# A change to a kernel

A Trainium2 kernel in Tile. Each change is traced through the code before it is run; then its result is given, and at the end why.

## The inputs

From the reference program:

~~~python
D_MODEL = 1024
BATCH = 1
SEQ = 128
DEPTH = 2
DEC_BATCH = 1
DEC_SEQ = 512
PAST_LEN = 128
GRID_W = 64
N_HEADS_A = 4
HEAD_DIM_A = 64
V_DIM_A = 2 * HEAD_DIM_A
QK_WIDTH = N_HEADS_A * 2 * HEAD_DIM_A
WIDTH_A = N_HEADS_A * V_DIM_A
N_GROUPS_B = 4
CHUNK = 128
GROUP_DIM_B = 128
WIDTH_B = N_GROUPS_B * GROUP_DIM_B
IN_WIDTH_0 = 2 * QK_WIDTH + WIDTH_A + 2 * WIDTH_B
MIX_WIDTH_0 = WIDTH_A + WIDTH_B
WIDTH_C = D_MODEL
CONV_W = 3
D_FF = 4 * D_MODEL
ROPE_BASE = 10000.0
ROPE_PAIRS = HEAD_DIM_A // 4
LN_EPS = 1e-5
Q_BLOCK = 128
ALPHA = (2 * DEPTH) ** 0.25
BETA = (8 * DEPTH) ** -0.25
LAMBDA_INIT_0 = 0.8 - 0.6 * math.exp(-0.3 * 0)
kernel_name = 'hybrid_diffattn_sgu_shortconv_deepnorm_step'
_drawn_inputs = setup_inputs
def setup_inputs(seed: int = 0) -> dict:
    key = jax.random.key(seed)
    ks = iter(jax.random.split(key, 64))
    f = jnp.float32
    d = D_MODEL
    def nrm(shape, scale):
        return jax.random.normal(next(ks), shape, f) * scale
    return {
        'x_prompt': nrm((BATCH, SEQ, d), 1.0),
        'x_sample': nrm((DEC_BATCH, DEC_SEQ, d), 1.0),
        'cache_k0': nrm((DEC_BATCH, PAST_LEN, N_HEADS_A, 2, HEAD_DIM_A), 1.0),
        'cache_v0': nrm((DEC_BATCH, PAST_LEN, N_HEADS_A, V_DIM_A), 1.0),
        'c': nrm((DEC_BATCH, d), 1.0),
        'c_ctx': nrm((d,), 1.0),
        'w_mod0': nrm((d, 6 * d), d ** -0.5),
        'b_mod0': nrm((6 * d,), 0.02),
        'w_in0': nrm((d, IN_WIDTH_0), d ** -0.5),
        'lambda_q1_0': nrm((HEAD_DIM_A,), 0.1),
        'lambda_k1_0': nrm((HEAD_DIM_A,), 0.1),
        'lambda_q2_0': nrm((HEAD_DIM_A,), 0.1),
        'lambda_k2_0': nrm((HEAD_DIM_A,), 0.1),
        'subln_g0': 1.0 + nrm((V_DIM_A,), 0.02),
        'sgu_w0': nrm((N_GROUPS_B, CHUNK, CHUNK), CHUNK ** -0.5),
        'sgu_b0': 1.0 + nrm((N_GROUPS_B, CHUNK), 0.02),
        'w_out0': nrm((MIX_WIDTH_0, d), BETA * MIX_WIDTH_0 ** -0.5),
        'ln_mix_g0': 1.0 + nrm((d,), 0.02),
        'ln_mix_b0': nrm((d,), 0.02),
        'w_ff1_0': nrm((d, D_FF), d ** -0.5),
        'w_ff2_0': nrm((D_FF, d), BETA * D_FF ** -0.5),
        'ln_ff_g0': 1.0 + nrm((d,), 0.02),
        'ln_ff_b0': nrm((d,), 0.02),
        'w_mod1': nrm((d, 6 * d), d ** -0.5),
        'b_mod1': nrm((6 * d,), 0.02),
        'w_in1': nrm((d, 3 * WIDTH_C), d ** -0.5),
        'conv_w1': nrm((CONV_W, WIDTH_C), CONV_W ** -0.5),
        'w_out1': nrm((WIDTH_C, d), BETA * WIDTH_C ** -0.5),
        'ln_mix_g1': 1.0 + nrm((d,), 0.02),
        'ln_mix_b1': nrm((d,), 0.02),
        'w_ff1_1': nrm((d, D_FF), d ** -0.5),
        'w_ff2_1': nrm((D_FF, d), BETA * D_FF ** -0.5),
        'ln_ff_g1': 1.0 + nrm((d,), 0.02),
        'ln_ff_b1': nrm((d,), 0.02),
    }
def setup_inputs(seed=0):
    import zlib
    import numpy as np
    out = dict(_drawn_inputs(seed))
    spreads = {}
    factors = {'cache_k0': 3.418,
     'cache_v0': 3.065,
     'lambda_q1_0': 28.324,
     'lambda_k1_0': 44.278,
     'lambda_q2_0': 3.991,
     'lambda_k2_0': 64.0,
     'subln_g0': 39.679,
     'sgu_b0': 26.508,
     'ln_mix_g1': 2.713,
     'ln_mix_b1': 2.922,
     'ln_ff_g1': 7.706,
     'ln_ff_b1': 7.812}
    for name, (base, spread) in spreads.items():
        noise = np.random.default_rng([zlib.crc32(name.encode()), seed]).standard_normal(out[name].shape)
        drawn = base * np.exp(spread * noise) if base else spread * noise
        out[name] = __import__('jax').numpy.asarray(drawn.astype(out[name].dtype))
    for name, factor in factors.items():
        out[name] = (out[name] * factor).astype(out[name].dtype)
    return out
~~~

## The kernel

This version passes the check below. Parts that the changes do not touch are left out, as marked.

~~~python
from contextlib import ExitStack, nullcontext
import numpy as np
import concourse.bass as bass
import concourse.tile as tile
from concourse import mybir
F32 = mybir.dt.float32
F32R = mybir.dt.float32r
I32 = mybir.dt.int32
AF = mybir.ActivationFunctionType
ALU = mybir.AluOpType
AX = mybir.AxisListType
PSUM = bass.MemoryType.PSUM
P = 128
D = 1024
KT = D // P
NS = 512
NP = 128
T = NS + NP
HALF = 320
NH = 4
DEPTH = 2
ALPHA = (2 * DEPTH) ** 0.25
EPS = 1e-5
LAMBDA_INIT = 0.2
QK_SCALE = 0.125
SEGS = {0: [(0, HALF, 0)], 1: [(HALF, NS, 0), (NS, T, 1)]}
COLS = {0: (0, HALF), 1: (HALF, T)}
FULL = [(0, NS, 0), (NS, T, 1)]
LOOKAHEAD = 3
AHEAD = 36
WARM = (10, 10)
ORDER = ("F a1 C0 V0 b1 a2 X0 F V1 b2 F a3 F F N0 C1 M0 b3 V2 a4 "
         "b4 V3 a5 b5 F F V4 X1 F F F F C2 a6 N1 F M1 V5 b6 X2 "
         "F V6 N2 a7 b7 F F C3 F M2 V7 X3 N3 M3").split()
def build(ctx, tc, io):
    nc = tc.nc
    V, S, G = nc.vector, nc.scalar, nc.gpsimd
    const = ctx.enter_context(tc.tile_pool(name="const", bufs=1))
    hp = ctx.enter_context(tc.tile_pool(name="hp", bufs=16))
    rawp = ctx.enter_context(tc.tile_pool(name="rawp", bufs=4))
    w1p = ctx.enter_context(tc.tile_pool(name="w1p", bufs=4))
    dramp = ctx.enter_context(tc.tile_pool(name="dramp", bufs=1, space=bass.MemoryType.DRAM))
    def split(hl, src):
        S.copy(out=hl[:, 0], in_=src)
        V.tensor_tensor(out=hl[:, 1], in0=src, in1=hl[:, 0].bitcast(F32), op=ALU.subtract)
    PASSES = ((0, 0), (0, 1), (1, 0))
    def mm3(ps, lhs, rhs, first, last):
        for n, (i, j) in enumerate(PASSES):
            nc.tensor.matmul(ps, lhs(i), rhs(j), start=first and n == 0, stop=last and n == 2)
    wpools = [w1p]
    stream = {"loaded": 0, "next": 0, "w": {}, "slot": 0}
    NSTRIP = io["wall"].shape[0]
    def raw_tile():
        return rawp.tile([P, D], F32, name="raw")
    def prepare(i):
        raw = raw_tile()
        nc.sync.dma_start(out=raw, in_=io["wall"][i])
        pool = wpools[stream["slot"] % len(wpools)]
        stream["slot"] += 1
        w = pool.tile([P, 2, D], F32R, name="w")
        split(w, raw)
        stream["w"][i] = w
    def prefetch(i):
        while stream["loaded"] <= min(i, NSTRIP - 1):
            prepare(stream["loaded"])
            stream["loaded"] += 1
    def strip(ahead=True, behind=None):
        i = stream["next"]
        stream["next"] += 1
        if ahead:
            prefetch(i + LOOKAHEAD)
        with nullcontext() if behind is None else tc.issue_after(behind.ins):
            step_background()
        return stream["w"].pop(i)
    def load(name, shape, src=None, pool=const, start=nc.sync.dma_start):
        t = pool.tile(shape, F32, name=name)
        start(out=t, in_=io[name] if src is None else src)
        return t
    start_dma = []
    def in_turn():
        return tc.issue_after(start_dma[-1].ins) if start_dma else nullcontext()
    def start_load(out, in_):
        with in_turn():
            start_dma.append(nc.sync.dma_start(out=out, in_=in_))
    cT = load("cT", [P, KT, 2], start=start_load)
    sel0 = load("sel0", [P, 2], start=start_load)
    bmod = [load("bmod0", [P, 48], start=start_load), None]
    mean_h = const.tile([P, P], F32, name="mean_h")
    G.memset(mean_h, 1.0 / P)
    mean_w = const.tile([P, P], F32, name="mean_w")
    G.memset(mean_w, 1.0 / D)
    eps_t = const.tile([P, 1], F32, name="eps_t")
    G.memset(eps_t, EPS)
    cs = const.tile([P, KT, 32], F32, name="cs")
    G.memset(cs, 0.0)
    silu = S.activation(out=cs[:, :, 0:2], in_=cT, func=AF.Silu)
    with tc.issue_after(silu.ins):
        S.preload_act_table_set("natural_log_exp_and_others")
    modT = [const.tile([P, 2, 6, KT], F32, name=f"modT{i}") for i in range(2)]
    def mod_finish(views):
        for out, in0, in1, scale in views:
            if scale:
                V.scalar_tensor_tensor(out=out, in0=in0, scalar=1.0, in1=in1, op0=ALU.add, op1=ALU.add)
            else:
                V.tensor_tensor(out=out, in0=in0, in1=in1, op=ALU.add)
    def mod_section(layer, sec, ps, rows):
        for k in range(KT):
            raw = raw_tile()
            nc.sync.dma_start(out=raw, in_=io[f"wmod{layer}"][k * P:(k + 1) * P, sec * D:(sec + 1) * D])
            for j in range(4):
                nc.tensor.matmul(ps[32 * j:32 * j + 32, 0:256], cs[:, k, :], raw[:, j * 256:(j + 1) * 256],
                                 start=k == 0, stop=k == KT - 1)
            yield
        msb = rows()
        S.copy(out=msb[:, 0:256], in_=ps[:, 0:256])
        p2 = ps[:, 256:272].rearrange("p (f j i) -> p f j i", f=2, j=4)
        for f in range(2):
            nc.tensor.matmul(p2[:, f], msb[:, f * P:(f + 1) * P], sel.rearrange("p (j i) -> p j i", j=4),
                             start=True, stop=True)
        pv = p2.rearrange("p f j i -> p j f i")
# ... lines 121 to 124 left out
    def mod_products(layer, sec, rows):
        for f in range(KT):
            raw = raw_tile()
            nc.sync.dma_start(out=raw, in_=io["wmodT"][6 * layer + sec - 5, f])
            for i in range(2):
                out = raw if i == 1 else tp.tile([P, D], mybir.dt.bfloat16, name="unused", tag="acc", bufs=1)
                V.scalar_tensor_tensor(out=out, in0=raw, scalar=1.0, in1=rows[:, i], op0=ALU.mult, op1=ALU.mult,
                                       accum_out=modT[layer][:, i, sec, f:f + 1])
            yield
        mod_finish([(modT[layer][:, i, sec, :], modT[layer][:, i, sec, :],
                     bmod[layer][:, sec * KT:(sec + 1) * KT], sec in (1, 4)) for i in range(2)])
    def mod_products_of(sections, rows):
        for layer, sec in sections:
            yield from mod_products(layer, sec, rows)
    def mod_sections(sections, tile_, rows):
        for layer, sec in sections:
            yield from mod_section(layer, sec, tile_(), rows)
    background = []
    def behind(gen, rate):
        background.append([gen, rate])
    def step_background(n=None):
        while background:
            gen, rate = background[0]
            for _ in range(rate if n is None else n):
                if next(gen, "end") == "end":
                    background.pop(0)
                    break
            else:
                return
            if n is None:
                return
    def mod_load(f):
        raws = []
        for a in range(2):
            raws.append(hp.tile([P, 4, 2 * P], F32, name="mraw", tag="h"))
            start_load(raws[a], io["wstart"][f, a])
        return raws
    def mod_products_start(raws, ps):
        for a in range(2):
            for j in range(4):
                nc.tensor.matmul(ps[32 * j:32 * j + 32, 0:2 * P], cs[:, 4 * a + j, :], raws[a][:, j],
                                 start=a == 0, stop=a == 1)
    input_done = []
    def mod_finish_start(f, ps, rows):
        msb = rows()
        with nullcontext() if f == 0 else tc.issue_after(input_done[f - 1][0].ins):
            S.copy(out=msb[:, 0:2 * P], in_=ps[:, 0:2 * P])
        p2 = ps[:, 2 * P:2 * P + 4].rearrange("p (s i) -> p s i", s=2)
        for s in range(2):
            nc.tensor.matmul(p2[:, s, :], msb[:, s * P:(s + 1) * P], sel0, start=True, stop=True)
        mod_finish([(modT[0][:, :, s, f], p2[:, s, :],
                     bmod[0][:, s * KT + f:s * KT + f + 1].broadcast_to([P, 2]), s == 1) for s in range(2)])
    def modulate(hl, x, sc, sh, segs, tmp_pool, c0):
        lo, hi = segs[0][0], segs[-1][1]
        hf = tmp_pool.tile([P, hi - lo], F32, name="hf")
        for a, b, i in segs:
            S.activation(out=hf[:, a - lo:b - lo], in_=x[:, a - c0:b - c0], func=AF.Identity, scale=sc(i), bias=sh(i))
        S.copy(out=hl[:, 0, lo:hi], in_=hf)
        V.tensor_tensor(out=hl[:, 1, lo:hi], in0=hf, in1=hl[:, 0, lo:hi].bitcast(F32), op=ALU.subtract)
    def htile(name):
        return hp.tile([P, 2, T], F32R, name=name, tag="h")
    p1 = ExitStack()
    pa = ExitStack()
    ep = pa.enter_context(tc.tile_pool(name="ep", bufs=4, side="right"))
    atp = pa.enter_context(tc.tile_pool(name="atp", bufs=1, side="right"))
    p1c = p1.enter_context(tc.tile_pool(name="p1c", bufs=1))
    qkp = p1.enter_context(tc.tile_pool(name="qkp", bufs=2))
    rp = p1.enter_context(tc.tile_pool(name="rp", bufs=2))
    sp = p1.enter_context(tc.tile_pool(name="sp", bufs=4))
    p0 = ExitStack()
    mmp = p0.enter_context(tc.tile_pool(name="mm0", bufs=7, space=PSUM))
    msp = p0.enter_context(tc.tile_pool(name="msp", bufs=1, space=PSUM))
    def rows1():
        return rp.tile([P, 512], F32, name="rows", tag="s1")
    hin, xs, ms = [None] * KT, [None] * (KT // 2), [None] * KT
    def start_x(j, half):
        if xs[j] is None:
            xs[j] = hp.tile([P, 2, T], F32, name="x", tag="h")
        k = slice(0, 2) if half is None else slice(half, half + 1)
        start_load(xs[j][:, k], io["xT"][:, 2 * j + k.start:2 * j + k.stop])
    start_raw = []
    def start_strip(half=None):
        if half != 1:
            start_raw.append(raw_tile())
        c = slice(0, D) if half is None else slice(half * 512, half * 512 + 512)
        start_load(start_raw[-1][:, c], io["wall"][len(start_raw) - 1][:, c])
    def start_split(i, half=None, after=()):
        if i not in stream["w"]:
            stream["w"][i] = w1p.tile([P, 2, D], F32R, name="w")
            stream["slot"] += 1
            stream["loaded"] += 1
        w, raw = stream["w"][i], start_raw[i]
        c = slice(0, D) if half is None else slice(half * 512, half * 512 + 512)
        with ExitStack() as order:
            for ins in after:
                order.enter_context(tc.issue_after(ins.ins))
            S.copy(out=w[:, 0, c], in_=raw[:, c])
            V.tensor_tensor(out=w[:, 1, c], in0=raw[:, c], in1=w[:, 0, c].bitcast(F32), op=ALU.subtract)
    def start_mod(k):
        ms[k] = msp.tile([P, 512], F32, name="ms")
        mod_products_start(raws.pop(k), ms[k])
    def start_input(k):
        mod_finish_start(k, ms[k], rows1)
        hin[k] = htile(f"hin{k}")
        x, hf = xs[k // 2][:, k % 2], rp.tile([P, T], F32, name="hf", bufs=3)
        for a, b, i in FULL:
            sc, sh = modT[0][:, i, 1, k:k + 1], modT[0][:, i, 0, k:k + 1]
            act = S.activation(out=hin[k][:, 0, a:b], in_=x[:, a:b], func=AF.Identity, scale=sc, bias=sh)
            V.tensor_scalar(out=hf[:, a:b], in0=x[:, a:b], scalar1=sc, scalar2=sh, op0=ALU.mult, op1=ALU.add)
        low = V.tensor_tensor(out=hin[k][:, 1], in0=hf, in1=hin[k][:, 0].bitcast(F32), op=ALU.subtract)
        input_done.append((act, low))
    start_ps = {}
    def start_products(i, k, halves=(0, 1)):
        wv = stream["w"][k // 2].rearrange("p a (k i c) -> p a k i c", k=2, i=4)
        for half in halves:
            c0, c1 = COLS[half]
            if (i, half) not in start_ps:
                start_ps[i, half] = mmp.tile([P, HALF], F32, name="mm")
            mm3(start_ps[i, half], lambda a: wv[:, a, k % 2, i, :], lambda a: hin[k][:, a, c0:c1], k == 0, k == KT - 1)
    raws = {0: mod_load(0)}
    start_strip(0)
    start_x(0, 0)
    raws[1] = mod_load(1)
    start_strip(1)
    start_x(0, 1)
    with tc.manual_schedule(engines={mybir.EngineType.PE}):
        start_ps[3, 0] = mmp.tile([P, HALF], F32, name="mm")
        def keep_warm(n):
            for _ in range(n):
                nc.tensor.matmul(start_ps[3, 0][:, 0:P], mean_w, mean_w, start=True, stop=True)
        def start_next(k):
            start_mod(k)
            if k + 2 < KT:
                raws[k + 2] = mod_load(k + 2)
            if k % 2 == 0 and k + 2 < KT:
                start_strip()
                start_x(k // 2 + 1, None)
        keep_warm(WARM[0])
        start_next(0)
        start_split(0, 0)
        start_input(0)
        keep_warm(WARM[1])
        start_split(0, 1, input_done[0])
        start_next(1)
        start_products(0, 0)
        start_input(1)
        for k in range(KT):
            if k > 0:
                start_products(0, k)
            start_products(1, k)
            if k > 0 and k + 2 < KT:
                start_next(k + 2)
            start_products(2, k)
            if k == 0:
                start_next(2)
            if k + 2 < KT:
                start_input(k + 2)
            start_products(3, k, (0,))
            if k % 2 == 0 and k + 2 < KT:
                start_split(k // 2 + 1, None, input_done[k + 2])
        for k in range(KT):
            start_products(3, k, (1,))
    late = ExitStack()
    late.enter_context(in_turn())
    silu_rows = dramp.tile([2, D], F32, name="silu_rows")
    for i in range(2):
        nc.sync.dma_start(out=silu_rows[i].rearrange("(k p) -> p k", p=P), in_=cs[:, :, i])
    cosT = load("cosT", [P, NS], pool=p1c)
    sinT = load("sinT", [P, NS], pool=p1c)
    def proj_halves(w):
        wv = w.rearrange("p a (k c) -> p a k c", k=KT)
        for half in range(2):
            c0, c1 = COLS[half]
            ps = mmp.tile([P, HALF], F32, name="mm")
            for k in range(KT):
                mm3(ps, lambda i: wv[:, i, k, :], lambda i: hin[k][:, i, c0:c1], k == 0, k == KT - 1)
            yield half, c0, c1, ps
    shuf = [(j + 16) % 32 for j in range(32)]
    def qk_result(kind, h, f):
        if kind == "k":
            nc.sync.dma_start(out=io["new_k"][:, h], in_=f[:, NS:T])
    def rotary(kind, h, f):
        s1 = rp.tile([P, NS], F32, name="s1")
        V.stream_shuffle(out=s1, in_=f[:, 0:NS], mask=shuf)
        V.tensor_tensor(out=s1, in0=s1, in1=sinT, op=ALU.mult)
        V.tensor_tensor(out=f[:, 0:NS], in0=f[:, 0:NS], in1=cosT, op=ALU.mult)
        V.tensor_tensor(out=f[:, 0:NS], in0=f[:, 0:NS], in1=s1, op=ALU.add)
        if kind == "q":
            t = qkp.tile([P, 2, T], F32R, name="q")
            split(t, f)
        else:
            t = qkp.tile([P, 2, P + T], F32R, name="k")
            ck = rp.tile([P, P], F32, name="ck", bufs=1)
            nc.sync.dma_start(out=ck, in_=io["ckT"][:, h])
            split(t[:, :, 0:P], ck)
            split(t[:, :, P:P + T], f)
        return t
    vt = []
    def token_major(consume, tile_, between=None):
        for block in range(2):
            ws = [strip() for _ in range(2)]
            wv = [w.rearrange("p a (k c) -> p a k c", k=4) for w in ws]
            for t in range(T // P):
                ps = tile_([P, 256])
                for k in range(KT):
                    mm3(ps, lambda i: hin[k][:, i, t * P:(t + 1) * P], lambda i: wv[k // 4][:, i, k % 4, :],
                        k == 0, k == KT - 1)
                consume(t, block, ps)
            if block == 0 and between is not None:
                between()
    def v_consume(t, block, ps):
        cols = slice(256 * block, 256 * block + 256)
        if block == 0:
            vt.append(hp.tile([P, 2, 512], F32R, name=f"v{t}", tag="h"))
        hl = vt[t]
        if t == 4:
            f = rp.tile([P, 256], F32, name="nv", tag="s1")
            S.copy(out=f, in_=ps)
            nc.sync.dma_start(out=io["new_v"][:, cols], in_=f)
        S.copy(out=hl[:, 0, cols], in_=ps)
        V.tensor_tensor(out=hl[:, 1, cols], in0=ps, in1=hl[:, 0, cols].bitcast(F32), op=ALU.subtract)
    def softmax_pair(q, k, qc, kc, nkeys):
        e = (ep.tile([P, nkeys], F32, name="e", tag="e") if nkeys > P else ep.tile([P, P], F32, name="ec", bufs=1), ep.tile([P, nkeys], F32, name="f", tag="f", bufs=1))
        st = sp.tile([P, 2, 3], F32, name="st")
        nhalf = 2 if nkeys > 512 else 1
        n = nkeys // nhalf
        sc = scp.tile([P, 2, 2, 512], F32, name="sc")
        for b in range(nhalf):
            for m, (x, y) in enumerate(PASSES):
                for i in range(2):
                    r = slice(64 * i, 64 * i + 64)
                    nc.tensor.matmul(sc[:, i, b, 0:n], q[r, x, qc:qc + P], k[r, y, kc + b * n:kc + (b + 1) * n],
                                     start=m == 0, stop=m == 2)
        for i in range(2):
            V.tensor_reduce(out=st[:, i, 0:1], in_=sc[:, i, 0:nhalf, 0:n], axis=AX.XY, op=ALU.max)
        V.tensor_scalar(out=st[:, :, 1:2], in0=st[:, :, 0:1], scalar1=-QK_SCALE, scalar2=None, op0=ALU.mult)
        for i in range(2):
            S.activation(out=e[i].rearrange("p (b n) -> p b n", b=nhalf), in_=sc[:, i, 0:nhalf, 0:n], func=AF.Exp,
                         scale=QK_SCALE, bias=st[:, i, 1:2], accum_out=st[:, i, 2:3])
        cf = sp.tile([P, 2], F32, name="cf")
        V.reciprocal(out=cf, in_=st[:, :, 2])
        V.tensor_tensor(out=cf, in0=cf, in1=sigs, op=ALU.mult)
        S.mul(out=e[1], in_=e[1], mul=cf[:, 1:2])
        V.scalar_tensor_tensor(out=e[0], in0=e[0], scalar=cf[:, 0:1], in1=e[1], op0=ALU.mult, op1=ALU.add)
        return e[0]
    cv = None
    def softmaxes(h, pair):
        return [softmax_pair(*qk[h], (2 * pair + b) * P, 0, P + NS) for b in range(2)]
    heads = {}
    def values(h, pair, es):
        hv = slice(h * P, (h + 1) * P)
        vs = [cv] + vt[0:4]
        if pair == 0:
            heads[h] = ap.tile([P, 512], F32, name="po"), rp.tile([P, T], F32, name="hf", bufs=3)
        po, o = heads[h]
        at = atp.tile([P, 2, 5, 2 * P], F32R, name="at")
        for kts in ((0, 1), (2, 3), (4,)):
            pt = ap.tile([P, 2, 2, P], F32, name="pt")
            for n, kt in enumerate(kts):
                for b in range(2):
                    nc.tensor.transpose(pt[:, n, b, :], es[b][:, kt * P:(kt + 1) * P], ident)
            pv = pt[:, 0:len(kts)].rearrange("p n b q -> p n (b q)")
            ks = slice(kts[0], kts[-1] + 1)
            S.copy(out=at[:, 0, ks], in_=pv)
# ... lines 389 to 392 left out
        S.copy(out=o[:, qs], in_=po[:, qs])
    def context_values(h, e):
        pt = ap.tile([P, 2, 2, P], F32, name="pt")
        pp = pt[:, 0, 0, :]
        nc.tensor.transpose(pp, e, ident)
        atq = rp.tile([P, 2, P], F32R, name="atq", tag="sq", bufs=1)
        S.copy(out=atq[:, 0], in_=pp)
        V.tensor_tensor(out=atq[:, 1], in0=pp, in1=atq[:, 0].bitcast(F32), op=ALU.subtract)
        pp = pt[:, 0, 1, :]
        mm3(pp, lambda i: vt[4][:, i, h * P:(h + 1) * P], lambda i: atq[:, i, :], True, True)
        S.copy(out=heads[h][1][:, NS:T], in_=pp)
    def attention_scales(h):
        o = heads.pop(h)[1]
        mix = htile(f"mix{h}")
        r = rp.tile([P, T], F32, name="sq", tag="sq", bufs=1)
        S.activation(out=r, in_=o, func=AF.Square)
        split(mix, r)
        for c0, c1, _ in FULL:
            ss = ap.tile([P, c1 - c0], F32, name="ss", tag="pt")
            for i in range(2):
                nc.tensor.matmul(ss, mean_hr, mix[:, i, c0:c1], start=i == 0, stop=i == 1)
            S.copy(out=r[:, c0:c1], in_=ss)
        return h, o, r, mix
    def attention_norm(h, o, r, mix):
        e = rp.tile([P, T], F32, name="hf", bufs=3)
        S.activation(out=e, in_=r, func=AF.Ln, bias=epss)
        S.activation(out=e, in_=e, func=AF.Exp, scale=-0.5)
        V.scalar_tensor_tensor(out=o, in0=r, scalar=thr, in1=o, op0=ALU.is_lt, op1=ALU.mult)
        V.scalar_tensor_tensor(out=r, in0=r, scalar=epss, in1=e, op0=ALU.add, op1=ALU.mult)
        V.tensor_tensor(out=r, in0=r, in1=e, op=ALU.mult)
        V.scalar_tensor_tensor(out=e, in0=r, scalar=3.0, in1=e, op0=ALU.subtract, op1=ALU.mult)
        V.scalar_tensor_tensor(out=o, in0=e, scalar=subg8, in1=o, op0=ALU.mult, op1=ALU.mult)
        split(mix, o)
        mixes.append(mix)
    vc = []
    def g_consume(t, block, ps):
        bn = sp.tile([P, 2, 6], F32, name="bn")
        mv = sp.tile([P, 2, 2], F32, name="mv")
        f = rp.tile([P, 256], F32, name="gf", tag="s1")
        S.copy(out=f, in_=ps)
# ... lines 433 to 435 left out
        r0 = sp.tile([P, 2], F32, name="gr0")
        a = sp.tile([P, 2], F32, name="ga")
        S.activation(out=r0, in_=mv[:, :, 1], func=AF.Ln, bias=eps_t)
        S.activation(out=r0, in_=r0, func=AF.Exp, scale=-0.5)
        V.tensor_tensor(out=a, in0=r0, in1=r0, op=ALU.mult)
        V.scalar_tensor_tensor(out=a, in0=mv[:, :, 1], scalar=EPS, in1=a, op0=ALU.add, op1=ALU.mult)
        V.tensor_scalar(out=a, in0=a, scalar1=-0.5, scalar2=1.5, op0=ALU.mult, op1=ALU.add)
        V.tensor_tensor(out=r0, in0=r0, in1=a, op=ALU.mult)
# ... lines 444 to 446 left out
        if block == 0:
            vc.append(hp.tile([P, 2, 512], F32R, name=f"vc{t}", tag="h"))
        split(vc[t][:, :, 256 * block:256 * block + 256], f)
    qk = {}
    fs = []
    for i in range(4):
        strip(False)
        kind, h, f = "qk"[i % 2], i // 2, hp.tile([P, T], F32, name="f", tag="h")
        for half in range(2):
            S.copy(out=f[:, slice(*COLS[half])], in_=start_ps[i, half])
        qk_result(kind, h, f)
        fs.append((kind, h, f))
    p0.close()
    mean_hr = const.tile([P, P], F32R, name="mean_hr")
    with tc.issue_after(silu.ins):
        S.copy(out=mean_hr, in_=mean_h)
    qk[0] = [rotary(*f) for f in fs[0:2]]
# ... lines 464 to 466 left out
    lamv = rp.tile([P, 4, 64], F32, name="lamv", tag="s1")
    nc.sync.dma_start(out=lamv, in_=io["lamv"].rearrange("(o a) b -> o a b", o=1).broadcast_to([P, 4, 64]))
    lp = rp.tile([P, 2, 64], F32, name="lp", tag="s1")
    V.tensor_tensor(out=lp, in0=lamv[:, 0::2, :], in1=lamv[:, 1::2, :], op=ALU.mult)
    ls = sp.tile([P, 2], F32, name="ls")
    V.reduce_sum(out=ls, in_=lp, axis=AX.X)
    S.activation(out=ls, in_=ls, func=AF.Exp)
    lam = sp.tile([P, 1], F32, name="lam")
    V.tensor_tensor(out=lam, in0=ls[:, 0:1], in1=ls[:, 1:2], op=ALU.subtract)
    V.tensor_scalar(out=lam, in0=lam, scalar1=LAMBDA_INIT, scalar2=None, op0=ALU.add)
    pw = sp.tile([P, 1], F32, name="pw")
    V.scalar_tensor_tensor(out=pw, in0=lam, scalar=-1.0, in1=lam, op0=ALU.mult, op1=ALU.max)
    V.tensor_scalar(out=pw, in0=pw, scalar1=1.0, scalar2=None, op0=ALU.max)
    V.tensor_scalar(out=pw.bitcast(I32), in0=pw.bitcast(I32), scalar1=0x7F800000, scalar2=None, op0=ALU.bitwise_and)
    sg = sp.tile([P, 1], F32, name="sg")
    V.tensor_scalar(out=sg.bitcast(I32), in0=pw.bitcast(I32), scalar1=-1.0, scalar2=float(0x7F000000),
                    op0=ALU.mult, op1=ALU.add)
    sigs = const.tile([P, 2], F32, name="sigs")
    V.tensor_copy(out=sigs[:, 0:1], in_=sg)
    V.tensor_tensor(out=sigs[:, 1:2], in0=lam, in1=sg, op=ALU.mult)
    V.tensor_scalar(out=sigs[:, 1:2], in0=sigs[:, 1:2], scalar1=-1.0, scalar2=None, op0=ALU.mult)
    thr = const.tile([P, 1], F32, name="thr")
    V.tensor_scalar(out=thr, in0=sg, scalar1=3.4028234e38 / P, scalar2=sg, op0=ALU.mult, op1=ALU.mult)
    epss = const.tile([P, 1], F32, name="epss")
    V.tensor_scalar(out=epss, in0=sg, scalar1=EPS, scalar2=sg, op0=ALU.mult, op1=ALU.mult)
    V.tensor_scalar(out=epss, in0=epss, scalar1=1e-30, scalar2=None, op0=ALU.max)
    subg8 = const.tile([P, 1], F32, name="subg8")
    V.tensor_scalar(out=subg8, in0=subg, scalar1=-0.5 * (1.0 - LAMBDA_INIT), scalar2=None, op0=ALU.mult)
    scp = pa.enter_context(tc.tile_pool(name="scp", bufs=1, space=PSUM, side="right", reuse_waits="tile"))
    ap = p1.enter_context(tc.tile_pool(name="ap", bufs=1, space=PSUM, reuse_waits="tile"))
    mmp = p1.enter_context(tc.tile_pool(name="mmp", bufs=2, space=PSUM, reuse_waits="tile"))
    def rowtile():
        return ap.tile([P, 512], F32, name="mod", tag="po")
    mixes = []
    behind(mod_sections([(0, 2), (0, 3)], rowtile, rows1), 4)
    prefetch(5)
    bmod[1] = load("bmod1", [P, 48])
    lnp = load("lnp", [P, 8, KT])
    convw = load("convw", [P, 3, KT])
    es = softmaxes(0, 0)
    late.close()
    token_major(v_consume, lambda shape: mmp.tile(shape, F32, name="mm"),
                lambda: qk.update({1: [rotary(*f) for f in fs[2:4]]}))
    step_background(99)
    cvr = ep.tile([P, 512], F32, name="cvr", tag="e")
    nc.sync.dma_start(out=cvr, in_=io["cv"])
    cv = p1c.tile([P, 2, 512], F32R, name="cv")
    split(cv, cvr)
    sgu_raw = ep.tile([P, 4 * P], F32, name="sgu_raw", tag="e")
    nc.sync.dma_start(out=sgu_raw, in_=io["sguT"])
    sgu = p1c.tile([P, 2, 4 * P], F32R, name="sgu")
    split(sgu, sgu_raw)
    us = []
    def gates(tag, width):
        u = qkp.tile([P, 2, width], F32, name="u", tag=tag)
        for g in range(2):
            us.append(u[:, g, 0:T])
            for half, c0, c1, ps in proj_halves(strip()):
                S.copy(out=us[-1][:, c0:c1], in_=ps)
                yield
    def fillers():
        for h in (2, 3):
            qk[h] = []
            for kind in "qk":
                f = rp.tile([P, T], F32, name="hf", bufs=3)
                for half, c0, c1, ps in proj_halves(strip()):
                    S.copy(out=f[:, c0:c1], in_=ps)
                    if half == 1:
                        qk_result(kind, h, f)
                        qk[h].append(rotary(kind, h, f))
                    yield
        yield from gates("q", T)
        yield from gates("k", P + T)
    fill, rows, context, norms_ = fillers(), {0: es}, {}, {}
    for op, n in ((word[0], int(word[1:] or 0)) for word in ORDER):
        if op in "ab":
            b = "ab".index(op)
            rows.setdefault(n, []).append(softmax_pair(*qk[n // 2], (2 * (n % 2) + b) * P, 0, P + NS))
        elif op == "V":
            values(n // 2, n % 2, rows.pop(n))
        elif op == "C":
            context[n] = softmax_pair(*qk[n], NS, P + NS, P)
        elif op == "X":
            context_values(n, context.pop(n))
        elif op == "N":
            norms_[n] = attention_scales(n)
        elif op == "M":
            attention_norm(*norms_.pop(n))
        else:
            next(fill)
    pa.close()
    sgub = rp.tile([P, 4, P], F32, name="sgub", tag="sq", bufs=1)
    nc.sync.dma_start(out=sgub, in_=io["sgub"].rearrange("(o a) b -> o a b", o=1).broadcast_to([P, 4, P]))
    xp = ctx.enter_context(tc.tile_pool(name="xp", bufs=1, side="right", reuse_waits="tile"))
    mmq = ctx.enter_context(tc.tile_pool(name="mmq", bufs=4, space=PSUM, side="right", reuse_waits="tile"))
    xa = xp.tile([P, KT, T], F32, name="xa")
# ... lines 563 to 565 left out
    def mm_tile(shape):
        mm_count[0] += 1
        return (mmp if mm_count[0] % 3 == 0 else mmq).tile(shape, F32, name="mm")
# ... lines 569 to 571 left out
    def gate(layer, sec, m):
        return lambda i: modT[layer][:, i, sec, m:m + 1]
    def accumulate(m, half, ps, gt, scale_x=False):
        for a, b, i in SEGS[half]:
            if scale_x:
                S.mul(out=xa[:, m, a:b], in_=xa[:, m, a:b], mul=ALPHA)
            V.scalar_tensor_tensor(out=xa[:, m, a:b], in0=ps[:, a - COLS[half][0]:b - COLS[half][0]], scalar=gt(i),
                                   in1=xa[:, m, a:b], op0=ALU.mult, op1=ALU.add)
    sums = {}
    def running_sum(m, half):
        c0, c1 = COLS[half]
        if m == 0:
            sums[half] = lp2.tile([P, HALF], F32, name=f"sum{half}")
        elif m == 1:
            V.tensor_tensor(out=sums[half], in0=xa[:, 0, c0:c1], in1=xa[:, 1, c0:c1], op=ALU.add)
        else:
            V.tensor_tensor(out=sums[half], in0=sums[half], in1=xa[:, m, c0:c1], op=ALU.add)
    def products(w, nk, srcs, half, m0=0):
        wv = w.rearrange("p a (k c) -> p a k c", k=KT)
        c0, c1 = COLS[half]
        ps = mm_tile([P, HALF])
        for k in range(nk):
            mm3(ps, lambda i: wv[:, i, m0 + k, :], lambda i: srcs[k][:, i, c0:c1], k == 0, k == nk - 1)
        return ps
    def run_block(items, order, norm=None):
        if order == "alt":
            for it in items:
                w = it[0]()
                for half in range(2):
                    it[1](w, half)
        else:
            ws = [it[0]() for it in items]
            for half in range(2):
                for it, w in zip(items, ws):
                    it[1](w, half)
                if norm is not None:
                    norm(half)
    def fetch():
        return strip()
    def oa_item(s):
        def go(w, half):
            for mm in range(2):
                m = 2 * s + mm
                ps = products(w, 4, mixes[0:4], half, 4 * mm)
                accumulate(m, half, ps, gate(0, 2, m), scale_x=True)
        return (fetch, go)
    def os_item(s):
        def go(w, half):
            for mm in range(2):
                m = 2 * s + mm
                ps = products(w, 4, mixes[4:8], half, 4 * mm)
                accumulate(m, half, ps, gate(0, 2, m))
                running_sum(m, half)
        return (fetch, go)
    oa, os_ = [oa_item(s) for s in range(4)], [os_item(s) for s in range(4)]
    def steps(gen, n=1):
        for _ in range(n):
            next(gen, None)
    def oa_steps():
        for s in range(2):
            wv = fetch().rearrange("p a (k c) -> p a k c", k=KT)
            for half in range(2):
                c0, c1 = COLS[half]
                for mm in range(2):
                    ps = mm_tile([P, HALF])
                    for k in range(4):
                        for n, (a, b) in enumerate(PASSES):
                            nc.tensor.matmul(ps, wv[:, a, 4 * mm + k, :], mixes[k][:, b, c0:c1],
                                             start=k == 0 and n == 0, stop=k == 3 and n == 2)
                            yield
                    accumulate(2 * s + mm, half, ps, gate(0, 2, 2 * s + mm), scale_x=True)
    pl = ap.tile([P, 4, P], F32, name="pl", tag="po")
    first = oa_steps()
    steps(first, AHEAD)
    def mixed(dst, t, g):
        gs = slice(g * P, (g + 1) * P)
        for n, (a, b) in enumerate(PASSES):
            nc.tensor.matmul(dst, vc[t][:, a, gs], sgu[:, b, gs], start=n == 0, stop=n == 2)
            steps(first)
    for g in range(4):
        ps = mm_tile([P, 4, P])
        for t in range(4):
            mixed(ps[:, t, :], t, g)
        tg = rp.tile([P, NS], F32, name="s1")
        V.tensor_tensor(out=tg.rearrange("p (t c) -> p t c", t=4), in0=ps,
                        in1=sgub[:, g:g + 1, :].broadcast_to([P, 4, P]), op=ALU.add)
        V.tensor_tensor(out=us[g][:, 0:NS], in0=tg, in1=us[g][:, 0:NS], op=ALU.mult)
    for g in range(4):
        mixed(pl[:, g, :], 4, g)
    steps(first, 99)
    tl = rp.tile([P, 4, P], F32, name="tl", tag="s1")
    V.tensor_tensor(out=tl, in0=pl, in1=sgub, op=ALU.add)
    for g in range(4):
        V.tensor_tensor(out=us[g][:, NS:T], in0=tl[:, g], in1=us[g][:, NS:T], op=ALU.mult)
        mix = htile(f"mix{4 + g}")
        split(mix, us[g])
        mixes.append(mix)
    p1.close()
    w2p = ctx.enter_context(tc.tile_pool(name="w2p", bufs=3, reuse_waits="tile"))
    tp = ctx.enter_context(tc.tile_pool(name="tp", bufs=2, reuse_waits="tile"))
    lp2 = ctx.enter_context(tc.tile_pool(name="lp2", bufs=1, reuse_waits="tile"))
    mmp = ctx.enter_context(tc.tile_pool(name="mmp2", bufs=2, space=PSUM, reuse_waits="tile"))
    stp = ctx.enter_context(tc.tile_pool(name="stp", bufs=2, space=PSUM, reuse_waits="tile"))
    mean_r = lp2.tile([P, P], F32R, name="mean_r")
    S.copy(out=mean_r, in_=mean_w)
    minus_mean = lp2.tile([P, P], F32, name="minus_mean")
    G.memset(minus_mean, -1.0 / D)
    unit = load("unit", [P, P], io["ident"], pool=lp2)
    def norm_params(layer, which):
        gi, bi = 4 * layer + 2 * which, 4 * layer + 2 * which + 1
        pr = lp2.tile([P, 6, KT], F32, name=f"np{layer}{which}")
        last = layer == 1 and which == 1
        f = 1.0 if last else ALPHA
        V.tensor_scalar(out=pr[:, 0, :], in0=lnp[:, gi, :], scalar1=f, scalar2=None, op0=ALU.mult)
        V.tensor_scalar(out=pr[:, 1, :], in0=lnp[:, bi, :], scalar1=f, scalar2=None, op0=ALU.mult)
        if not last:
            nl, sec = (layer, 3) if which == 0 else (1, 0)
            for i in range(2):
                V.tensor_tensor(out=pr[:, 2 + 2 * i, :], in0=lnp[:, gi, :], in1=modT[nl][:, i, sec + 1, :], op=ALU.mult)
# ... lines 691 to 693 left out
    def rsqrt(v):
        r = tp.tile([P, HALF], F32, name="r")
        S.activation(out=r, in_=v, func=AF.Ln, bias=eps_t)
        S.activation(out=r, in_=r, func=AF.Exp, scale=-0.5)
        q = tp.tile([P, HALF], F32, name="q", bufs=1)
        V.tensor_tensor(out=q, in0=r, in1=r, op=ALU.mult)
        V.scalar_tensor_tensor(out=q, in0=v, scalar=EPS, in1=q, op0=ALU.add, op1=ALU.mult)
        done = V.scalar_tensor_tensor(out=r, in0=q, scalar=3.0, in1=r, op0=ALU.subtract, op1=ALU.mult)
        return r, done
    def both(t):
        return t[:, None, :].broadcast_to([P, 2, HALF])
    moments = {}
    def tally(m, half):
# ... lines 707 to 710 left out
        if m == 1:
            first = tp.tile([P, HALF], F32R, name="first", tag="q", bufs=1)
            V.tensor_tensor(out=first, in0=xa[:, 0, c0:c1], in1=x, op=ALU.add)
            ps = stp.tile([P, HALF], F32, name="st")
            nc.tensor.matmul(ps, mean_r, first, start=True, stop=True)
            c = tp.tile([P, HALF], F32, name="q", bufs=1)
            S.mul(out=c, in_=ps, mul=KT / 2.0)
# ... lines 718 to 720 left out
            total = lp2.tile([P, HALF], F32, name=f"sum{half}")
            acc = tp.tile([P, 2, HALF], F32, name="acc", bufs=1)[:, half]
            V.tensor_tensor(out=total, in0=xa[:, 0, c0:c1], in1=x, op=ALU.add)
            S.activation(out=acc, in_=xa[:, 0, c0:c1], func=AF.Square)
            moments[half] = total, acc
        total, acc = moments[half]
        sq = tp.tile([P, HALF], F32, name="sq1", tag="sq")
        S.activation(out=sq, in_=x, func=AF.Square)
        apart = half == 1 and m == KT - 1
        if not apart:
            if m > 1:
                V.tensor_tensor(out=total, in0=total, in1=x, op=ALU.add)
            V.tensor_tensor(out=acc, in0=acc, in1=sq, op=ALU.add)
        if m == KT - 1:
            mean = stp.tile([P, HALF], F32, name="st")
            sq_mean = stp.tile([P, HALF], F32, name="st")
            nc.tensor.matmul(mean, mean_w, total, start=True, stop=not apart)
            nc.tensor.matmul(sq_mean, mean_w, acc, start=True, stop=not apart)
            centred = {}
            if apart:
                nc.tensor.matmul(mean, mean_w, x, start=False, stop=True)
                done = nc.tensor.matmul(sq_mean, mean_w, sq, start=False, stop=True)
                with tc.issue_after(done.ins):
                    for k in range(KT // 2, KT):
                        centred[k] = mmq.tile([P, HALF], F32, name="mm")
                        nc.tensor.matmul(centred[k], unit, xa[:, k, c0:c1], start=True, stop=False)
                        nc.tensor.matmul(centred[k], minus_mean, total, start=False, stop=False)
                        nc.tensor.matmul(centred[k], minus_mean, x, start=False, stop=True)
            moments[half] = mean, sq_mean, centred
    def final_norm(half, pr):
        c0, c1 = COLS[half]
        mean, sq_mean, centred = moments[half]
        def centre(j):
            xv = xa[:, 2 * j:2 * j + 2, c0:c1]
            return V.tensor_tensor(out=xv, in0=xv, in1=both(mean), op=ALU.subtract)
        def scale(j):
            xv = xa[:, 2 * j:2 * j + 2, c0:c1]
            if 2 * j in centred:
                for k in (2 * j, 2 * j + 1):
                    ins = V.scalar_tensor_tensor(out=xa[:, k, c0:c1], in0=centred[k], scalar=-0.5, in1=r, op0=ALU.mult,
                                                 op1=ALU.mult)
            else:
# ... lines 763 to 772 left out
        v = tp.tile([P, HALF], F32, name="v", tag="relu", bufs=4)
        S.activation(out=v, in_=mean, func=AF.Square)
        V.tensor_tensor(out=v, in0=sq_mean, in1=v, op=ALU.subtract)
        ins = V.tensor_scalar(out=v, in0=v, scalar1=0.0, scalar2=None, op0=ALU.max)
# ... lines 777 to 788 left out
    def layer_norm(half, pr, hs):
        c0, c1 = COLS[half]
        mu = stp.tile([P, HALF], F32, name="st")
        nc.tensor.matmul(mu, mean_w, sums[half], start=True, stop=True)
        acc = tp.tile([P, 2, HALF], F32, name="acc", bufs=1)
        for j in range(KT // 2):
# ... lines 795 to 798 left out
            else:
                sq = tp.tile([P, 2, HALF], F32, name="sq")
                S.activation(out=sq, in_=xv, func=AF.Square)
                V.tensor_tensor(out=acc, in0=acc, in1=sq, op=ALU.add)
        var = stp.tile([P, HALF], F32, name="st")
# ... lines 804 to 813 left out
    def norms(layer, which):
# ... lines 815 to 817 left out
        def norm(half):
            if last:
                final_norm(half, pr)
            else:
                layer_norm(half, pr, hs)
        def residual(ins):
            with tc.issue_after(ins.ins):
                for half in range(2):
                    c0, c1 = COLS[half]
                    for k in range(KT):
                        S.activation(out=xa[:, k, c0:c1], in_=xa[:, k, c0:c1], func=AF.Identity,
                                     scale=pr[:, 0, k:k + 1], bias=pr[:, 1, k:k + 1])
# ... lines 830 to 834 left out
    def ff(layer, hs, residual, following, then=None):
        for j in range(4):
            hid, lows = {}, [None]
            def up_item(m):
                def go(w, half):
                    if m not in hid:
                        hid[m] = htile(f"hid{m}")
                    ps = products(w, KT, hs, half)
                    c0, c1 = COLS[half]
                    r = tp.tile([P, HALF], F32, name="relu", bufs=4)
                    S.activation(out=r, in_=ps, func=AF.Relu)
                    evac.append(S.activation(out=hid[m][:, 0, c0:c1], in_=r, func=AF.Square))
                    V.tensor_tensor(out=r, in0=r, in1=ps, op=ALU.mult)
                    lows[0] = V.tensor_tensor(out=hid[m][:, 1, c0:c1], in0=r, in1=hid[m][:, 0, c0:c1].bitcast(F32), op=ALU.subtract)
                return (fetch, go)
            def down_item(m):
                def go(w, half):
                    ps = products(w, KT, [hid[k] for k in range(KT)], half)
                    accumulate(m, half, ps, gate(layer, 5, m))
                    if j == 3:
                        (running_sum if layer == 0 else tally)(m, half)
                return (lambda: strip(behind=lows[0]), go)
# ... lines 857 to 876 left out
    srp = p2.enter_context(tc.tile_pool(name="srp", bufs=1, reuse_waits="tile"))
    srows = srp.tile([P, 2, D], F32, name="srows")
    nc.sync.dma_start(out=srows, in_=silu_rows.rearrange("(o a) b -> o a b", o=1).broadcast_to([P, 2, D]))
    def mods():
        behind(mod_products_of([(0, 5)], srows), 4)
        behind(mod_products_of([(1, sec) for sec in range(6)], srows), 1)
    hs, norm, residual = ff(0, hs, residual, (0, 1), mods)
    p2.close()
    zp = ctx.enter_context(tc.tile_pool(name="zp", bufs=1, reuse_waits="tile"))
    zb = [zp.tile([P, T + 3], F32, name=f"zb{n}") for n in range(2)]
# ... lines 887 to 890 left out
    def zcols(a):
        return a + 1 if a < NS else a + 2
    def in_item(f, kind):
        def go(w, half):
# ... lines 895 to 898 left out
            if kind == "c":
                st["c", half] = tp.tile([P, HALF], F32, name="cg", tag="relu", bufs=4)
# ... lines 901 to 905 left out
            else:
                if half == 0:
                    st["by"] = hp.tile([P, 2, T], F32, name=f"by{f}", tag="h")
# ... lines 909 to 912 left out
    def conv(f, z, b, y):
        for c0, c1, _ in FULL:
            n = c1 - c0
            z0 = zcols(c0) - 1
            V.tensor_scalar(out=y[:, c0:c1], in0=z[:, z0:z0 + n], scalar1=convw[:, 0, f:f + 1], scalar2=None,
                            op0=ALU.mult)
            for d in (1, 2):
                V.scalar_tensor_tensor(out=y[:, c0:c1], in0=z[:, z0 + d:z0 + d + n], scalar=convw[:, d, f:f + 1],
                                       in1=y[:, c0:c1], op0=ALU.mult, op1=ALU.add)
        V.tensor_tensor(out=b, in0=b, in1=y, op=ALU.mult)
        mixes[f] = htile(f"mx{f}")
        split(mixes[f], b)
# ... lines 925 to 930 left out
    def o1_item(m):
        def go(w, half):
            ps = products(w, KT, mixes, half)
            accumulate(m, half, ps, gate(1, 2, m))
            running_sum(m, half)
        return (fetch, go)
# ... lines 937 to 941 left out
def _strip(w, m):
    return w[:, m * P:(m + 1) * P].reshape(KT, P, P).transpose(1, 0, 2).reshape(P, D)
# ... lines 944 to 947 left out
    def qk(h):
        strips.append(_strip(w_in0, h))
        strips.append(_strip(w_in0, 4 + h))
    def token(c0):
        for block in range(2):
            for s in range(2):
                a = w_in0[s * 512:(s + 1) * 512, c0 + 256 * block:c0 + 256 * block + 256]
                strips.append(a.reshape(4, P, 256).transpose(1, 0, 2).reshape(P, D))
    qk(0)
    qk(1)
    first = np.stack(strips).reshape(4, P, KT // 2, 2, P).transpose(2, 1, 3, 0, 4).reshape(4, P, D)
# ... lines 959 to 965 left out
    for half in range(2):
# ... lines 967 to 969 left out
    def mlp(w1, w2):
        for j in range(4):
            strips.extend(_strip(w1, 8 * j + m) for m in range(KT))
            strips.extend(_strip(w2[j * D:(j + 1) * D], m) for m in range(KT))
# ... lines 974 to 987 left out
    for half in range(2):
# ... lines 989 to 1026 left out
_OUTS = {"yT": (P, KT, T), "new_k": (P, NH, P), "new_v": (P, 512)}
def _results(r):
    y = np.asarray(r["yT"]).transpose(2, 1, 0).reshape(T, D)
    nk = np.asarray(r["new_k"]).transpose(2, 1, 0).reshape(1, NP, NH, 2, 64)
    nv = np.asarray(r["new_v"]).reshape(1, NP, NH, P)
    return y[None, NS:], y[None, :NS], nk, nv
def trace(nc, arrays):
    io = {n: nc.dram_tensor(n, a.shape, F32, kind="ExternalInput").ap() for n, a in arrays.items()}
    io.update({n: nc.dram_tensor(n, s, F32, kind="ExternalOutput").ap() for n, s in _OUTS.items()})
    with tile.TileContext(nc) as tc, ExitStack() as ctx:
        build(ctx, tc, io)
def kernel(**inputs):
    import concourse.bacc as bacc
    from concourse.bass_utils import run_bass_kernel_spmd
    arrays = _layout(inputs)
    nc = bacc.Bacc("TRN2", target_bir_lowering=False, num_devices=1)
    trace(nc, arrays)
    r = run_bass_kernel_spmd(nc, [arrays], core_ids=[0])
    return _results(r.results[0])
~~~

## The check

Each version is built for the chip and then run in the instruction-level simulator with its race detector on. The run must end, and the outputs must be finite and agree with the reference within bounds. A version can fail by a data race, a semaphore race, a deadlock, NaN or inf, wrong values, a read of memory that it has not written, or a refusal by the build. The simulator fills memory that was never written with NaN and refuses most reads of bytes that still belong to an earlier tile. Tile gives a tile its slot at its first write; tiles of one tag take their slots in the order in which the code first writes them, while other ready work may be reordered; a deadlock over slots is found when the kernel is built.

## Change 1, to the kernel above

~~~diff
--- before.py
+++ after.py
@@ -239,7 +239,8 @@
         for half in halves:
             c0, c1 = COLS[half]
             if (i, half) not in start_ps:
-                start_ps[i, half] = mmp.tile([P, HALF], F32, name="mm")
+                start_ps[i, half] = (msp.tile([P, 512], F32, name="ms")[:, 0:HALF] if (i, half) == (3, 1) else
+                                     mmp.tile([P, HALF], F32, name="mm"))
             mm3(start_ps[i, half], lambda a: wv[:, a, k % 2, i, :], lambda a: hin[k][:, a, c0:c1], k == 0, k == KT - 1)
     raws = {0: mod_load(0)}
     start_strip(0)
@@ -258,7 +259,8 @@
                 raws[k + 2] = mod_load(k + 2)
             if k % 2 == 0 and k + 2 < KT:
                 start_strip()
-                start_x(k // 2 + 1, None)
+                for j in {0: (1,), 2: (2, 3)}.get(k, ()):
+                    start_x(j, None)
         keep_warm(WARM[0])
         start_next(0)
         start_split(0, 0)
@@ -271,19 +273,25 @@
         for k in range(KT):
             if k > 0:
                 start_products(0, k)
+            if k == KT - 2:
+                start_input(KT - 1)
             start_products(1, k)
-            if k > 0 and k + 2 < KT:
+            if 0 < k < KT - 3:
                 start_next(k + 2)
             start_products(2, k)
             if k == 0:
                 start_next(2)
-            if k + 2 < KT:
+            if k < KT - 3:
                 start_input(k + 2)
             start_products(3, k, (0,))
+            if k == KT - 3:
+                start_next(KT - 1)
+            if k == KT - 2:
+                for kk in range(KT - 1):
+                    start_products(3, kk, (1,))
             if k % 2 == 0 and k + 2 < KT:
                 start_split(k // 2 + 1, None, input_done[k + 2])
-        for k in range(KT):
-            start_products(3, k, (1,))
+        start_products(3, KT - 1, (1,))
     late = ExitStack()
     late.enter_context(in_turn())
     silu_rows = dramp.tile([2, D], F32, name="silu_rows")
@@ -316,7 +324,8 @@
             t = qkp.tile([P, 2, P + T], F32R, name="k")
             ck = rp.tile([P, P], F32, name="ck", bufs=1)
             nc.sync.dma_start(out=ck, in_=io["ckT"][:, h])
-            split(t[:, :, 0:P], ck)
+            with tc.issue_after(input_done[-1][0].ins), tc.issue_after(input_done[-1][1].ins):
+                split(t[:, :, 0:P], ck)
             split(t[:, :, P:P + T], f)
         return t
     vt = []
@@ -348,18 +357,24 @@
         st = sp.tile([P, 2, 3], F32, name="st")
         nhalf = 2 if nkeys > 512 else 1
         n = nkeys // nhalf
-        sc = scp.tile([P, 2, 2, 512], F32, name="sc")
+        scs = []
+        for i in range(2):
+            sc = scp.tile([P, 2, 512], F32, name="sc")
+            scs.append(sc)
+        first = None
         for b in range(nhalf):
             for m, (x, y) in enumerate(PASSES):
-                for i in range(2):
+                for i in (1, 0):
                     r = slice(64 * i, 64 * i + 64)
-                    nc.tensor.matmul(sc[:, i, b, 0:n], q[r, x, qc:qc + P], k[r, y, kc + b * n:kc + (b + 1) * n],
-                                     start=m == 0, stop=m == 2)
+                    with nullcontext() if first is None else tc.issue_after(first.ins):
+                        ins = nc.tensor.matmul(scs[i][:, b, 0:n], q[r, x, qc:qc + P],
+                                               k[r, y, kc + b * n:kc + (b + 1) * n], start=m == 0, stop=m == 2)
+                    first = first or ins
         for i in range(2):
-            V.tensor_reduce(out=st[:, i, 0:1], in_=sc[:, i, 0:nhalf, 0:n], axis=AX.XY, op=ALU.max)
+            V.tensor_reduce(out=st[:, i, 0:1], in_=scs[i][:, 0:nhalf, 0:n], axis=AX.XY, op=ALU.max)
         V.tensor_scalar(out=st[:, :, 1:2], in0=st[:, :, 0:1], scalar1=-QK_SCALE, scalar2=None, op0=ALU.mult)
         for i in range(2):
-            S.activation(out=e[i].rearrange("p (b n) -> p b n", b=nhalf), in_=sc[:, i, 0:nhalf, 0:n], func=AF.Exp,
+            S.activation(out=e[i].rearrange("p (b n) -> p b n", b=nhalf), in_=scs[i][:, 0:nhalf, 0:n], func=AF.Exp,
                          scale=QK_SCALE, bias=st[:, i, 1:2], accum_out=st[:, i, 2:3])
         cf = sp.tile([P, 2], F32, name="cf")
         V.reciprocal(out=cf, in_=st[:, :, 2])
@@ -492,7 +507,7 @@
     V.tensor_scalar(out=epss, in0=epss, scalar1=1e-30, scalar2=None, op0=ALU.max)
     subg8 = const.tile([P, 1], F32, name="subg8")
     V.tensor_scalar(out=subg8, in0=subg, scalar1=-0.5 * (1.0 - LAMBDA_INIT), scalar2=None, op0=ALU.mult)
-    scp = pa.enter_context(tc.tile_pool(name="scp", bufs=1, space=PSUM, side="right", reuse_waits="tile"))
+    scp = pa.enter_context(tc.tile_pool(name="scp", bufs=2, space=PSUM, side="right", reuse_waits="tile"))
     ap = p1.enter_context(tc.tile_pool(name="ap", bufs=1, space=PSUM, reuse_waits="tile"))
     mmp = p1.enter_context(tc.tile_pool(name="mmp", bufs=2, space=PSUM, reuse_waits="tile"))
     def rowtile():
~~~

### Trace

1. The diff, in order.
 - `start_products`: group (3,1) takes its PSUM bank from `msp` (tag "ms", 1 buffer) and not from `mmp`.
 - `start_next`: the x loads move. Call 0 loads x1, call 2 loads x2 and x3, call 4 loads none.
 - Start loop: `start_next(7)` moves to k=5 and `start_input(7)` to k=6. Seven eighths of (3,1) move into k=6, and the last eighth follows the loop.
 - `rotary`: the split of `ck` is queued behind the last start input on both engines.
 - `softmax_pair` and `scp`: one four-bank tile becomes two two-bank tiles, `bufs=2`. The i loop is reversed, with issue order behind the first matmul.

2. Start loop by hand, KT=8. Before the loop: `start_next(0)`, `start_input(0)`, `start_next(1)`, `start_products(0, 0)`, `start_input(1)`.
 - k=0: products (1,0), (2,0), `start_next(2)`, `start_input(2)`, (3,0) half 0, split 1 behind `input_done[2]`.
 - k=1: `start_next(3)` by `0 < k < KT - 3`, then `start_input(3)`.
 - k=4: `start_next(6)`, `start_input(6)`, split 3 behind `input_done[6]`, which that same trip has appended.
 - k=5: neither guarded call runs; products, then `start_next(7)`.
 - k=6: products (0,6), `start_input(7)`, (1,6), (2,6), (3,6) half 0, then (3,kk) half 1 for kk=0..6.
 - k=7: products on `hin[7]`, then (3,7) half 1 after the loop.
 Every mod and input index occurs once. `input_done` fills in the order 0..7, so `input_done[f - 1]` exists for f=7.

3. Is (3,1) still one accumulation group? Its start flag is `k == 0`, met at kk=0. Its stop comes with k=7 after the loop. In between, only kk=1..6 write it, on hin[0..6] and strips kk//2 = 0..3, all written by then. Each other group has its own bank, so no foreign `first_mm` clears its bits; the Trainium skill's PSUM page gives the zero region as the whole bank in the quadrants written. The group is complete.

4. Can the single "ms" slot be taken while ms[7] is needed? The writers in code order are ms[0]..ms[7], then (3,1). `start_mod(7)` writes at k=5, after the finish of ms[6] at k=4. `mod_finish_start(7)` copies columns 0:256 on ScalarE, puts p2 in columns 256:260 and reads p2 on VectorE, all in k=6 code before (3,0) half 1. Tile holds the first matmul of (3,1) until those readers finish. Could that wait close a cycle on PE, which runs in code order? VectorE's p2 read needs only the two small p2 matmuls, which stand earlier on PE. The ScalarE copy sits behind `input_done[6][0]`, whose input needs ms[6] and x3 and no later PE instruction. Nothing waits on a later PE instruction, so the wait is finite.

5. Banks of `p0`: mmp holds (3,0), (0,0), (0,1), (1,0), (1,1), (2,0), (2,1), seven tiles for seven buffers, and msp holds one. That makes eight of eight banks, and no mm tile now needs an eighth buffer. The `[P, 512]` tile is 2048 bytes, one bank, and the slice 0:320 fits. The slice is taken at once, so `start_ps[3, 1]` is an access pattern, legal as matmul output and as input of `S.copy(... in_=start_ps[i, half])`. That read precedes `p0.close()`.

6. x loads and the 16 "h" slots. Order of first writes: r0 (2), x0, r1 (2), r2 (2), x1, hin0, r3 (2), hin1, r4 (2), x2, x3: sixteen tiles. x3 therefore finds a slot without any reuse. hin2 is the seventeenth and needs a slot that r0 gave up after `start_mod(0)`, long before on PE. At r7 (k=3) the live tiles are r6 (2), x2, x3, hin0..hin4 (5) and r7 (2): eleven. Does the chained load queue block on something later? r5 needs slots from r0, r1 or x0, all consumed by inputs 0 and 1 and mods 0 and 1. No cycle results. x3 is read by inputs 6 and 7 and loaded at `start_next(2)`, as `{0: (1,), 2: (2, 3)}` says. Strips 0..3 still fill the four `rawp` slots, in calls 0, 2 and 4 after strip 0.

7. `rotary`: `input_done[-1]` is the pair of input 7, one ScalarE and one VectorE instruction, and `split` issues one on each engine. The edges point to older code and demand no data, and `late` holds only sync-queue order. `ck` is still loaded by the DMA just before, and Tile tracks that read. Input 7 needs nothing from this split or from later code, so these edges cannot make a loop.

8. `softmax_pair` space: a tile `[P, 2, 512]` F32 is 4096 bytes, two banks. Two buffers make four banks, the old tile's size. With `ap` (po and pt, one each) and `mmp` (2), the total is eight. Each (i, b) group lies in its own bank: `scs[i][:, b, 0:n]` with n=320 (640 keys) or 128 (context). `start` is m=0, so no group's clear reaches another.

9. Row tiles: i=0 and i=1 use partitions 0:64 and 64:128 of q and k, hence different row tiles. The Trainium skill says row tiles may not write one bank at the same time; here they write different tiles, so different banks. The reversed i loop changes no sum, since each group still runs m=0,1,2.

10. Slots of "sc": the i=1 tile is written first, although `tile()` came second. Slots go at first write, in code order, so the sequence is (i=1, i=0) per call. Suppose call n+1 takes one slot while the other tile of call n is live: does call n need anything from call n+1? Its reduces, Exp and reciprocal need its own matmuls, all earlier in first-write order than call n+1, and nothing from call n+1. With `issue_after`, the other matmuls follow the first, which itself has no such edge. Even if scs[1] of the next call gets the slot first, its partner only waits for the remaining Exp. No deadlock is left.

11. New names: `scs` is filled before use, and the local `first` starts as None, so `first or ins` keeps the first instruction; the use `done = nc.tensor.matmul(...)` with `done.ins` shows the return type. Reads `scs[i][:, 0:nhalf, 0:n]` have the old shape [P, nhalf, n] and cover exactly what was written. VectorE takes one PSUM input; writes go to SBUF.

12. The first `scp` tiles land on banks that `p0` used, (3,1)'s among them. Those tiles' last readers are the ScalarE copies traced before `p0.close()`, and the new pool waits per earlier tile. The left-out lines of `values` concern `ap` tiles, which keep their layout.

13. Weighing: the riskiest new access is (3,1)'s first write into the "ms" bank after ms[7]; it is closed by `start_input(KT - 1)` standing earlier in k=6, together with the tracked slot release. Next is the two-slot "sc" rotation, closed by step 10. No fault was found, and the forecast is that the version passes.

Verdict before the run: it passes the check (chance of passing: 90 in 100).

### Result

The version passed the check. It also gave the right result on a Trainium2 chip.

## Why change 1 passed

A near version deadlocked:

~~~text
DeadlockException: Deadlock detected!
Tile w_663 (needed by I-664, InstTensorCopy from kernel.py::44) is waiting for a slot of tag 'w' (without tag= or offset=, a tile's tag is its name) of pool 'w1p' (bufs=4); all of that tag's slots are held by w_155, w_266, w_367, w_460.
Tile mm_527 (needed by I-528, InstMatmult from kernel.py::49) is waiting for a slot of tag 'mm' (without tag= or offset=, a tile's tag is its name) of pool 'mm0' (bufs=7); all of that tag's slots are held by mm_127, mm_196, mm_200, mm_217, mm_221, mm_225, mm_229.
[cut]
~~~

From that version to this one:

~~~diff
--- before.py
+++ after.py
@@ -240,5 +240,6 @@
             c0, c1 = COLS[half]
             if (i, half) not in start_ps:
-                start_ps[i, half] = mmp.tile([P, HALF], F32, name="mm")
+                start_ps[i, half] = (msp.tile([P, 512], F32, name="ms")[:, 0:HALF] if (i, half) == (3, 1) else
+                                     mmp.tile([P, HALF], F32, name="mm"))
             mm3(start_ps[i, half], lambda a: wv[:, a, k % 2, i, :], lambda a: hin[k][:, a, c0:c1], k == 0, k == KT - 1)
     raws = {0: mod_load(0)}
@@ -259,5 +260,6 @@
             if k % 2 == 0 and k + 2 < KT:
                 start_strip()
-                start_x(k // 2 + 1, None)
+                for j in {0: (1,), 2: (2, 3)}.get(k, ()):
+                    start_x(j, None)
         keep_warm(WARM[0])
         start_next(0)
@@ -272,9 +274,9 @@
             if k > 0:
                 start_products(0, k)
+            if k == KT - 2:
+                start_input(KT - 1)
             start_products(1, k)
             if 0 < k < KT - 3:
                 start_next(k + 2)
-            elif k == KT - 2:
-                start_next(k + 1)
             start_products(2, k)
             if k == 0:
@@ -282,12 +284,12 @@
             if k < KT - 3:
                 start_input(k + 2)
-            elif k == KT - 2:
-                start_input(k + 1)
             start_products(3, k, (0,))
-            if k % 2 == 0 and k + 2 < KT:
-                start_split(k // 2 + 1, None, input_done[min(k + 2, len(input_done) - 1)])
+            if k == KT - 3:
+                start_next(KT - 1)
             if k == KT - 2:
                 for kk in range(KT - 1):
                     start_products(3, kk, (1,))
+            if k % 2 == 0 and k + 2 < KT:
+                start_split(k // 2 + 1, None, input_done[k + 2])
         start_products(3, KT - 1, (1,))
     late = ExitStack()
~~~

The place most easily broken is PSUM group (3,1). Its first seven eighths now run at k=6, before the k=7 products. At that point the seven "mm" tiles, (3,0) and (0..2, both halves), are all still open: each needs its k=7 matmuls, and `S.copy(... in_=start_ps[i, half])` frees them only afterwards. PE runs in code order inside `manual_schedule`, so an eighth "mm" tile could never get a slot.

The near version drew (3,1) from `mmp`. Its message fits: "mm_527 (needed by I-528, InstMatmult)" waits while seven tiles hold all 7 buffers; mm_527 is (3,1), the only tile that the start code takes from that pool beyond those seven. The wait on `w_663` is likely a consequence, since the four start strips stay held by unfinished products.

This version uses `msp.tile([P, 512], F32, name="ms")[:, 0:HALF]`. That one bank has ms[7] as its previous tenant. The readers of ms[7] belong to `start_input(KT - 1)`, which stands earlier in k=6, and they need no later PE instruction.

In the kernel before the change, the same `mmp` line was safe because (3,1) began after the whole k loop, when (0,0) could finish and be copied out. The rule, a slot is held until its tile's last access, fits the code and the message.

The trace in hindsight. Steps 4 and 5 decided it: seven "mm" tiles for seven buffers, and the ms slot freed by readers that stand before (3,1)'s first matmul. Step 5 did not spell out why an eighth tile would hang; the near version's run supplies that.

Two slips. Step 1 says that `start_next(7)` "moves to k=5": it already ran in k=5 before the change, and moves only within that trip, to after the products. The other is in step 3: "only kk=1..6 write it, on hin[0..6]". After the start matmul, kk=1..6 read hin[1..6]; hin[0] belongs to kk=0. The conclusion stands.

Step 12's "the new pool waits per earlier tile" rests on `reuse_waits="tile"`, whose meaning is not printed, so it is a guess that the pass supports. The pass also settles the slot doubts in steps 6 and 10 for the build. The chip run gave the right result.

To carry over. When accumulation groups are moved earlier on an engine scheduled in code order, count the PSUM tiles still open at that point against the tag's buffers, and check that the slot's previous readers depend only on instructions standing earlier.
